# A change to a kernel

A Trainium2 kernel in raw Bass. Each change is traced through the code before it is run; then its result is given, and at the end why.

## The inputs

From the reference program:

~~~python
D_MODEL = 1024
BATCH = 1
SEQ = 512
DEPTH = 2
HEAD_DIM = 64
A_HEADS = 8
B_HEADS = 4
DILATED_CONFIGS = ((128, 1), (512, 4), (2048, 16))
MAX_WINDOW = 2048
Q_BLOCK = 128
A_WIDTH = A_HEADS * HEAD_DIM
B_QK_WIDTH = B_HEADS * 2 * HEAD_DIM
B_V_WIDTH = B_HEADS * 2 * HEAD_DIM
ATTN_IN = 3 * A_WIDTH + 2 * B_QK_WIDTH + B_V_WIDTH
ATTN_OUT = A_WIDTH + B_V_WIDTH
ATTN_SPLITS = (A_WIDTH, 2 * A_WIDTH, 3 * A_WIDTH, 3 * A_WIDTH + B_QK_WIDTH, 3 * A_WIDTH + 2 * B_QK_WIDTH)
LRU_WIDTH = D_MODEL
LRU_BLOCKS = 8
LRU_BLOCK_WIDTH = LRU_WIDTH // LRU_BLOCKS
LRU_C = 8.0
REC_CONV = 4
FFN_DIM = 3 * D_MODEL
FFN_CONV = 3
N_EVEN = (DEPTH + 1) // 2
N_ODD = DEPTH // 2
NORM_EPS = 1e-6
NEG_INF = -1e30
CHUNK = 64
A_HEADS_2 = 4
A_W = A_HEADS_2 * HEAD_DIM
A_LEFT_CHUNKS = 8
A_MAX_REL = 128
B_Q_LORA = 256
B_KV_LORA = 128
B_NOPE = 64
B_ROPE = 32
B_V = 64
ROPE_THETA = 10000.0
C_HEADS = 4
C_W = C_HEADS * HEAD_DIM
FORGET_BIAS_MEAN = 3.0
CONV_CH = 256
CONV_K = 31
N_BRANCH = 4
def setup_inputs(seed=0):
    out = dict(first_inputs(seed))
    for name, value in second_inputs(seed + 1).items():
        if name != "x":
            out[name + "_2"] = value
    return out
def setup_inputs(seed=0):
    import zlib
    import numpy as np
    out = dict(_drawn_inputs(seed))
    spreads = {}
    factors = {'a_q_norm': 8.0,
     'a_k_norm': 8.0,
     'b_q_norm': 3.624,
     'b_k_norm': 3.981,
     'b_sub_norm': 3.399,
     'b_lam_q1': 8.0,
     'rec_norm': 4.439,
     'rec_gate_a_b': 8.0,
     'rec_gate_x_b': 8.0,
     'ffn_conv_b': 4.51,
     'b_gate_2': 8.0,
     'rel_bias_2': 5.346,
     'g_q_lat_2': 8.0,
     'g_kv_lat_2': 8.0,
     'b_dw_2': 4.952,
     'g_conv_ln_2': 9.099,
     'b_conv_ln_2': 26.928,
     'b_forget_2': 34.472,
     'g_ffn_2': 2.755}
    for name, (base, spread) in spreads.items():
        noise = np.random.default_rng([zlib.crc32(name.encode()), seed]).standard_normal(out[name].shape)
        drawn = base * np.exp(spread * noise) if base else spread * noise
        out[name] = __import__('jax').numpy.asarray(drawn.astype(out[name].dtype))
    for name, factor in factors.items():
        out[name] = (out[name] * factor).astype(out[name].dtype)
    return out
~~~

## The kernel

This version passes the check below. Parts that the changes do not touch are left out, as marked.

~~~python
import math
from contextlib import ExitStack
import numpy as np
import concourse.bass as bass
from concourse import mybir
F32 = mybir.dt.float32
F32R = mybir.dt.float32r
I32 = mybir.dt.int32
ALU = mybir.AluOpType
ACT = mybir.ActivationFunctionType
P = 128
S = 512
NB = 4
# ... lines 14 to 17 left out
LAG = 2
# ... lines 19 to 24 left out
    def tick(self, *events, by=1):
        self.n += by
        for event in events:
            self.at[event] = self.n
        return self.sem, by
class Blank:
    def then_inc(self, sem, by):
        pass
    def wait_ge(self, sem, value):
        pass
# ... lines 35 to 41 left out
    def wait_ge(self, signal, event=None):
        value = signal.n if event is None else signal.at[event] if self.counted else signal.at.get(event, 0)
        if self.seen.get(signal, 0) < value:
            self.seen[signal] = value
            self.on.wait_ge(signal.sem, value)
# ... lines 47 to 71 left out
    rope = np.zeros((P, 4), np.float32)
# ... lines 73 to 88 left out
def program(nc, x_in, small_in, fixed_in, heads_in, rel_in, pos_in, out):
    lay, nsmall = small_layout()
    ctx = ExitStack()
    with ctx:
# ... lines 93 to 104 left out
        with nc.sbuf_tensor("att", [P, 32, S], F32) as att:
# ... lines 106 to 114 left out
        tmp = sb("tmp", [P, 10, S])
# ... lines 116 to 121 left out
        hb = sb("hb", [P, 16])
        banks = [ctx.enter_context(nc.psum_tensor(f"ps{i}", [P, S], F32)) for i in range(8)]
# ... lines 124 to 137 left out
        sp8, s1, s2, s3, s4 = (spb[:, i, :] for i in range(5))
        def col(name, i=0, p0=0, p1=P):
            at = lay[name][0] + i
            return small[p0:p1, at:at + 1]
# ... lines 142 to 149 left out
        product = signal("product")
        mean = signal("mean")
        score, turned, mixed = signal("score"), signal("turned"), signal("mixed")
# ... lines 153 to 160 left out
        inverse = signal("inverse")
        scaled = signal("scaled")
        least = signal("least")
        weight = signal("weight")
        resid = signal("resid")
        taps = signal("taps")
        vec = signal("vec")
        step = signal("step")
# ... lines 169 to 188 left out
        def mat(name, layer, c0, kn=8, segs=None, lead=()):
            return [(name, (layer,) + lead, P * k, segs or [(c0, c0 + P)]) for k in range(kn)]
# ... lines 191 to 200 left out
        def attention_steps(stage, units, beside, behind=None):
            n_blocks = NB * units
            steps, later = [], []
            late = None
            for n in range(n_blocks + LAG):
                due, later = later[:1], later[1:]
# ... lines 207 to 212 left out
                if n >= LAG:
                    steps.append(("turn", n - LAG))
                    if late is not None:
                        steps.append(("mix", late))
                        later += ends_of(stage, late)
                        late = None
                    steps.append(("unturn", n - LAG))
# ... lines 220 to 232 stand in the diff
            return stage == "first" and u >= 4
# ... lines 234 to 248 left out
        after = unit_steps(3)
        parts0 = [[after[0], ("qk_root", 2), ("qk_norm", 2)], [after[1]], [after[2]], [after[3], ("qk_turn", 2)]]
        for p, after in ((3, unit_steps(4)), (4, unit_steps(5)), (5, vb_steps(0))):
# ... lines 252 to 254 left out
        for i, part in enumerate(parts0):
            beside0.setdefault(0 if i < 2 else i - 1 if i < 6 else i - 2, []).extend(part)
        last_vb = vb_steps(1)
        beside0[22] = [last_vb[0], ("qk_root", 7), ("qk_norm", 7)]
        beside0[23] = [("qk_turn", 7), last_vb[1]]
# ... lines 260 to 267 stand in the diff
        def qk_ready(n):
# ... lines 269 to 296 stand in the diff
            return range(NB * u, NB * u + NB)
# ... lines 298 to 307 stand in the diff
        rows = scratch.rearrange("h (p c) -> (h p) c", c=16)
        def tensor(T):
            pe = T.on
            free = [None] * 8
            ring = {"banks": [5, 6, 7], "i": -1}
# ... lines 313 to 319 left out
            def linear(bank, group, specs, rhs, operand, k0=0, k1=None, between=None):
                k1 = len(specs) if k1 is None else k1
# ... lines 322 to 347 left out
            def root(m):
                T.wait_ge(summed, (m, 7))
                T.wait_ge(ready, "ones")
                wait_bank(7)
                sum_over(7, ("root", m), one1024, [tmp[:, 0, :]])
                free[7] = (rooted, ("root", m))
            def root_by_token(m):
                T.wait_ge(inverse, ("root", m))
                wait_bank(7)
                for b in range(NB):
                    t = pe.matmul(banks[7][:, b:b + 1], rt[0:1, P * b:P * b + P], ones[0:1, 3, 0:1], start=True, stop=True)
                t.then_inc(*mean.tick(("by_token", m)))
                free[7] = (vec, ("by_token", m))
# ... lines 361 to 553 left out
            def rec_0(c):
                bg, bx = 2 * (c % 2), 2 * (c % 2) + 1
                linear(bg, ("rec_g", c), mat("rec_w_in", 0, P * c), xr, x_chunk(2))
                free[bg] = (act, ("rec_g", c))
                if c == 0:
                    root(2)
                linear(bx, ("rec_x", c), mat("rec_w_in", 0, 1024 + P * c), xr, x_chunk(2))
                free[bx] = (taps, ("rec", c))
            def rec_1(c):
# ... lines 563 to 583 stand in the diff
                va_segs = [(512, 768), (1696, 1952)]
                def plain(key, c0=0, segs=None):
                    bk = next_bank(key)
                    linear(bk, key, mat("w_in_2", L, c0, segs=segs), xr, x_chunk(m))
                    return bk
                def c_head(n, c0):
                    bk = plain(("c_head", L, n), c0)
                    free[bk] = (scaled, ("c_head", L, n))
                def gated(n, c):
                    b1, b2 = next_bank(("gate", L, n, c)), next_bank(("proj", L, n, c))
                    linear(b1, ("gate", L, n, c), mat("w_gate_2", L, 1024 * n + P * c), xr, x_chunk(m))
                    free[b1] = (act, ("gate", L, n, c))
                    linear(b2, ("proj", L, n, c), [("w_branch_2", (L, n), P * k, [(P * c, P * c + P)]) for k in range(2)],
                           [y[L, 2 * n], y[L, 2 * n + 1]], lambda k: T.wait_ge(low, ("y", L, 2 * n + k)))
                    free[b2] = (vec, ("gated", L, n, c))
                values(("va2", L), mat("w_in_2", L, 0, segs=va_segs), xr, m, 0)
# ... lines 600 to 611 stand in the diff
                        for which, (lhs, parts) in enumerate(((one256, (0, 1)), (one128, (2,)))):
                            bk = next_bank(("latent_norm", L, which))
                            for n in parts:
                                T.wait_ge(squared, ("latent", L, n))
# ... lines 616 to 737 left out
        def scalar(A):
# ... lines 739 to 745 left out
            def weights(group, k0=0):
                for n in opens.get((group, k0), ()):
                    while high_done["n"] < min(n + NPAIR, NSLAB):
                        slab_high(high_done["n"])
                        high_done["n"] += 1
# ... lines 751 to 777 left out
            def root(m):
                A.wait_ge(mean, ("root", m))
                A.wait_ge(ready, "ones")
                if m > 1:
                    A.wait_ge(inverse, ("root", m - 1))
                ac.activation(tmp[:, 3, :], banks[7][:], ACT.Sqrt, bias=eps, scale=1.0).then_inc(*rooted.tick(("root", m)))
# ... lines 784 to 831 left out
            def values_out(group, event, bank0, dst):
                for b in (1, 3):
                    A.wait_ge(product, (group, "block", b))
                    copy(dst(b), banks[bank0 + b][:], event + (b,), scale=rtok[:, b:b + 1])
# ... lines 836 to 850 left out
            for what, a in steps0:
# ... lines 852 to 877 left out
                elif what == "submean":
# ... lines 879 to 881 left out
                    ac.activation(tmp[:, 2, :], banks[3][:], ACT.Sqrt, bias=eps,
                                  scale=1.0).then_inc(*rooted.tick(("sub", a)))
# ... lines 884 to 896 left out
            def network(L, m):
                bc = lay["ffn_conv_b"][0] + 48 * L
                wc = lay["ffn_conv_w"][0] + 144 * L
                for part in range(2):
                    for c in range(12 * part, 12 * part + 12):
                        for half in range(2):
# ... lines 903 to 909 left out
                            ac.activation(tmp[:, 4 + j % 6, :], banks[j % 6][:], ACT.Identity,
                                          bias=small[:, bc + ch:bc + ch + 1],
                                          scale=small[:, wc + 3 * ch + 2:wc + 3 * ch + 3]).then_inc(
# ... lines 913 to 925 left out
                            square_chunk(m + 1, o - 1)
# ... lines 927 to 976 stand in the diff
            network(1, 3)
            A.wait_ge(vec, "angles")
            ac.activation(rp[64:128, :], tmp[64:128, 4, :], ACT.Sin).then_inc(*act.tick("rope"))
            def hybrid(L):
                m = 4 + 2 * L
                def gated(n, c, i):
                    weights(("gate", L, n, c))
                    weights(("proj", L, n, c))
                    A.wait_ge(scaled, ("gate", L, n, c))
                    if i >= 2:
                        A.wait_ge(vec, ("gated_sum", L, i - 2))
# ... lines 988 to 1001 stand in the diff
                    elif what == "latent_norms":
                        for which in range(2):
                            A.wait_ge(mean, ("latent", L, which))
                            ac.activation(tmp[:, 4 + which, :], banks[bank_of["latent_norm", L, which]][:], ACT.Sqrt,
                                          bias=eps, scale=1.0).then_inc(*rooted.tick(("latent", L, which)))
# ... lines 1007 to 1024 left out
                    elif what == "b_query":
                        weights(("b_query", L, a))
                        A.wait_ge(product, ("b_query", L, a))
                        copy(att[0:64, 8 + a, :], banks[bank_of["b_query", L, a]][0:64, :], ("b_query", L, a))
                    elif what == "d_input":
                        c, half = a
                        weights(("d", L, c, half))
                        if half:
                            A.wait_ge(scaled, ("d", L, c))
                            ac.activation(tmp[:, 8 + c, :], banks[bank_of["d", L, c, 1]][:], ACT.Tanh, scale=0.5).then_inc(
                                *act.tick(("d", L, c)))
                    elif what == "c_head":
                        weights(("c_head", L, a))
                    elif what == "gated":
                        gated(*a, 8 * a[0] + a[1])
                    elif what == "conv_var":
                        for c in range(2):
                            A.wait_ge(vec, ("centred", L, c))
                            ac.activation(tmp[:, 1 + c, :], dcon[:, c, :], ACT.Square).then_inc(*squared.tick(("conv", L, c)))
                    elif what == "conv_norm":
                        A.wait_ge(mean, ("conv_var", L))
                        ac.activation(tmp[:, 4, :], banks[0][:], ACT.Sqrt, bias=eps, scale=1.0).then_inc(
                            *rooted.tick(("conv", L)))
                    elif what == "conv_out":
                        for c in range(2):
                            A.wait_ge(vec, ("normed", L, c))
                            ac.activation(tmp[:, 8 + c, :], dcon[:, c, :], ACT.Silu, bias=col("b_conv_ln", 2 * L + c),
                                          scale=col("g_conv_ln", 2 * L + c)).then_inc(*act.tick(("silu", L, c)))
# ... lines 1053 to 1058 left out
                    elif what == "tap" and a[0] == 1 and a[1]:
# ... lines 1060 to 1064 left out
                        ac.activation(z, uu[:, c, 0:S - n], ACT.Copy, scale=col("w_dw", 62 * L + 31 * c + 30 - n)).then_inc(
# ... lines 1066 to 1070 left out
                    elif what == "mix":
                        A.wait_ge(mixed, (L, a))
                        take_high(y[L, a][0], banks[4][:], ("y", L, a))
                for c in range(8):
                    gated(3, c, 24 + c)
                    A.wait_ge(vec, ("gated_sum", L, 24 + c))
                    take_high(hid[:, c, :], att[:, 8 + c, :], ("merged", L, c))
                m = 5 + 2 * L
                for o in range(8):
                    weights(("w_o", L, o))
# ... lines 1081 to 1109 left out
        def vector(V):
            ve = V.on
            def chain(t):
                t.then_inc(*step.tick())
# ... lines 1114 to 1142 left out
            def residuals(at, group, m, name=None):
# ... lines 1144 to 1156 left out
            def root(m):
                V.wait_ge(rooted, ("root", m))
                ve.reciprocal(rt[:], tmp[:, 3, :]).then_inc(*inverse.tick(("root", m)))
            def scale(bank, group, m, event):
                V.wait_ge(product, group)
                V.wait_ge(inverse, ("root", m))
                ve.tensor_tensor(banks[bank][:], banks[bank][:], rt[:], ALU.mult).then_inc(*scaled.tick(event))
            def by_token(m, last_use):
                V.wait_ge(mean, ("by_token", m))
                for event in last_use:
                    V.wait_ge(moved, event)
                ve.tensor_copy(rtok, banks[7][:, 0:NB]).then_inc(*vec.tick(("by_token", m)))
            def values_out(group, event, bank0, dst):
                for b in (0, 2):
                    V.wait_ge(product, (group, "block", b))
                    ve.tensor_scalar(dst(b), banks[bank0 + b][:], rtok[:, b:b + 1], None, ALU.mult).then_inc(
                        *vec.tick(event + (b,)))
# ... lines 1174 to 1318 left out
            def log1p_exp_neg(dst, e_in, x2, r):
# ... lines 1320 to 1333 left out
                V.wait_ge(step)
            def softplus():
# ... lines 1336 to 1338 left out
                V.wait_ge(step)
                ve.tensor_tensor(s2, apar, s1, ALU.max).then_inc(*vec.tick("softplus_in"))
                V.wait_ge(act, "softplus")
                log1p_exp_neg(sp8, s2, s3, s4)
# ... lines 1343 to 1349 stand in the diff
                wc = lay["ffn_conv_w"][0] + 144 * L
                for part in range(2):
                    for c in range(12 * part, 12 * part + 12):
                        for half in range(2):
# ... lines 1354 to 1363 left out
                            ve.scalar_tensor_tensor(
                                out=b[:, 2:S], in0=ps[:, 0:S - 2], scalar=small[:, wc + 3 * ch:wc + 3 * ch + 1],
                                in1=b[:, 2:S], op0=ALU.mult, op1=ALU.add).then_inc(*taps.tick(("up", L, c, half)))
                        g, v = tmp[:, 4 + 2 * c % 6, :], tmp[:, 4 + (2 * c + 1) % 6, :]
                        V.wait_ge(act, ("gelu", L, c))
                        V.wait_ge(taps, ("up", L, c, 1))
# ... lines 1370 to 1372 left out
                        softplus()
# ... lines 1374 to 1384 stand in the diff
                    chain(ve.scalar_tensor_tensor(out=xc[:, n:S], in0=ps[:, 0:S - n], scalar=col("rec_conv_w", 4 * c + 3 - n),
                                                  in1=xc[:, n:S], op0=ALU.mult, op1=ALU.add))
                    V.wait_ge(step)
                ve.scalar_tensor_tensor(out=xc[:, 3:S], in0=ps[:, 0:S - 3], scalar=col("rec_conv_w", 4 * c),
                                        in1=xc[:, 3:S], op0=ALU.mult, op1=ALU.add).then_inc(*taps.tick(("rec", c)))
                if c >= 2:
                    V.wait_ge(product, ("rec_i", c - 2))
# ... lines 1392 to 1430 stand in the diff
            V.wait_ge(l_pos, "pos")
            V.wait_ge(l_common, "common")
            chain(ve.tensor_copy(kk, rp[r64, :].bitcast(I32)))
            V.wait_ge(step)
            chain(ve.tensor_scalar(ang, kk, ropec[r64, 0:1], None, ALU.mult))
            V.wait_ge(step)
            chain(ve.tensor_scalar(kk, ang, 1.0 / (2 * math.pi), ropec[r64, 1:2], ALU.mult, ALU.add))
            V.wait_ge(step)
# ... lines 1439 to 1452 left out
            def hybrid(L):
                m = 4 + 2 * L
                def c_head(n):
                    V.wait_ge(product, ("c_head", L, n))
                    V.wait_ge(inverse, ("root", m))
                    ve.scalar_tensor_tensor(out=att[:, n, :], in0=banks[bank_of["c_head", L, n]][:],
                                            scalar=-0.125 if n % 4 < 2 else 1.0, in1=rt[:], op0=ALU.mult,
                                            op1=ALU.mult).then_inc(*scaled.tick(("c_head", L, n)))
                def rotate(bank, dst, i):
                    a, b = tmp[64:96, 4 + 2 * (i % 2), :], tmp[64:96, 5 + 2 * (i % 2), :]
                    V.wait_ge(act, "rope")
                    ve.tensor_tensor(a, banks[bank][96:128, :], rp[96:128, :], ALU.mult)
                    chain(ve.tensor_tensor(b, banks[bank][64:96, :], rp[64:96, :], ALU.mult))
                    V.wait_ge(step)
                    return ve.tensor_tensor(dst, a, b, ALU.add)
                def gated(n, c, i):
                    g, acc = tmp[:, 6 + i % 2, :], att[:, 8 + c, :]
                    scale(bank_of["gate", L, n, c], ("gate", L, n, c), m, ("gate", L, n, c))
                    V.wait_ge(act, ("gate", L, n, c))
                    V.wait_ge(product, ("proj", L, n, c))
                    t = ve.tensor_tensor(g if n else acc, g, banks[bank_of["proj", L, n, c]][:], ALU.mult)
                    if n:
                        t.then_inc(*vec.tick(("gated", L, n, c)))
                        V.wait_ge(vec, ("gated", L, n, c))
                        V.wait_ge(vec, ("gated_sum", L, i - 8))
                        ve.tensor_tensor(acc, acc, g, ALU.add).then_inc(*vec.tick(("gated_sum", L, i)))
# ... lines 1479 to 1497 stand in the diff
                        r = tmp[:, 4 + a, :]
                        V.wait_ge(rooted, ("latent", L, a))
                        chain(ve.reciprocal(r, r))
                        if a == 0:
                            chain(ve.tensor_scalar(gl, small[:, ql:ql + 2], -(96.0 ** -0.5), None, ALU.mult))
                        V.wait_ge(step)
                        for n in ((0, 1), (2,))[a]:
                            g, b = (col("g_kv_lat", L) if a else gl[:, n:n + 1]), att[:, 8 + n, :]
                            V.wait_ge(squared, ("latent", L, n))
# ... lines 1507 to 1518 left out
                            ve.tensor_copy(att[0:64, 12 + a, :], banks[bank_of["b_key", L, a]][0:64, :]).then_inc(
                                *vec.tick(("b_key", L, a)))
                    elif what == "b_values":
                        V.wait_ge(product, ("b_values", L, 0))
                        ve.tensor_copy(att[:, 20, :], banks[bank_of["b_values", L, 0]][:]).then_inc(*vec.tick(("b_values", L, 0)))
# ... lines 1524 to 1528 left out
                    elif what == "d_input":
                        c, half = a
                        if half:
# ... lines 1532 to 1534 left out
                            ve.scalar_tensor_tensor(out=uu[:, c, :], in0=tmp[:, 8 + c, :], scalar=1.0,
                                                    in1=banks[bank_of["d", L, c, 0]][:], op0=ALU.add, op1=ALU.mult).then_inc(
# ... lines 1537 to 1539 left out
                                                    op1=ALU.mult).then_inc(*vec.tick(("u", L, c)))
                    elif what == "c_head":
                        c_head(a)
                    elif what == "gated":
                        gated(*a, 8 * a[0] + a[1])
                    elif what == "conv_mean":
                        for c in range(2):
                            V.wait_ge(mean, ("conv_mean", L))
                            if c:
                                V.wait_ge(pool, ("conv", L, 1, 30))
                            ve.tensor_tensor(dcon[:, c, :], dcon[:, c, :], banks[4][:], ALU.subtract).then_inc(
# ... lines 1551 to 1614 left out
                            unturn(L, a, 1)
                    elif what == "mix":
                        take_low(y[L, a], banks[4][:], ("y", L, a))
                for c in range(8):
                    gated(3, c, 24 + c)
                    take_low((hid[:, c, :], hid[:, 16 + c, :]), att[:, 8 + c, :], ("merged", L, c))
                m = 5 + 2 * L
                residuals((0, 1, 2, 3) * 2, ("w_o", L), m)
                for part in range(2):
                    for c in range(16 * part, 16 * part + 16):
                        if c == 0:
                            root(m)
                        b = tmp[:, 4 + c % 6, :]
                        V.wait_ge(product, ("up2", L, c))
                        V.wait_ge(inverse, ("root", m))
# ... lines 1630 to 1643 left out
        def gpsimd(G):
# ... lines 1645 to 1650 left out
            def weights(group, k0=0):
                for n in opens.get((group, k0), ()):
                    while low_done["n"] < min(n + NPAIR, NSLAB):
                        slab_low(low_done["n"])
                        low_done["n"] += 1
# ... lines 1656 to 1659 left out
            def rec_3(c):
                q = tmp[:, 4 + c % 4, :]
                G.wait_ge(vec, ("rec_scan", c))
                G.wait_ge(act, ("rec_g", c))
                gp.tensor_tensor(q, att[:, 8 + c, :], att[:, c, :], ALU.mult).then_inc(*pool.tick(("rec_h", c)))
            def rec_4(c):
                q = tmp[:, 4 + c % 4, :]
                G.wait_ge(high, ("rec_y", c))
# ... lines 1668 to 1681 stand in the diff
                for o, k0, k1 in rec_early.get(c, ()):
                    weights(("rec_out", o), k0)
# ... lines 1684 to 1691 stand in the diff
                    elif what == "d_input":
                        weights(("d", L) + a)
                    elif what == "rope":
# ... lines 1695 to 1714 left out
        def sync(Y):
# ... lines 1716 to 1721 left out
            def until(group, k0=0):
                if (group, k0) in opens:
                    n = opens[group, k0][-1] + NPAIR + NRAW
                    while fetched["n"] < min(n, NSLAB):
                        fetch(fetched["n"])
                        fetched["n"] += 1
# ... lines 1728 to 1744 left out
            for what, a in steps0:
# ... lines 1746 to 1749 left out
                elif what == "out":
                    until(("attn_out", a[0]), a[1])
                elif what == "score" and a % NB == 0 and a // NB + 1 < 8:
# ... lines 1753 to 1760 stand in the diff
                            Y.wait_ge(vec, ("rel", L if u else L - 1, 0 if u else 1, k))
# ... lines 1762 to 1867 left out
    weights = np.zeros((NSLAB, P, SLAB), np.float32)
    for i, at, width, (name, lead, k0, segs) in pieces:
# ... lines 1870 to 1881 left out
~~~

## The check

Each version is built for the chip and then run in the instruction-level simulator with its race detector on. The run must end, and the outputs must be finite and agree with the reference within bounds. A version can fail by a data race, a semaphore race, a deadlock, NaN or inf, wrong values, a read of memory that it has not written, or a refusal by the build. The simulator fills memory that was never written with NaN and refuses most reads of bytes that still belong to an earlier tile. The race detector takes semaphore waits and drains, with what follows from them, as order. Queue order serves between TensorE's matmuls and transposes, except in the row-tile case below; on another engine it does not order a compute instruction's write after an earlier compute instruction's read, whatever the distance. It also counts as data races, when nothing orders them, two engines on one PSUM bank and 32-partition quadrant, reads included; two matmuls from different row tiles of one tiling mode into one bank and quadrant; and two Pool instructions in which different Q7 cores both read or both write the same 16 partitions, the cores being counted from each operand's start partition. A wait on an engine's compute instruction covers its earlier compute instructions. Most reads of SBUF or PSUM bytes last written under another tensor's name are refused, padding included.

## Change 1, to the kernel above

~~~diff
--- before.py
+++ after.py
@@ -220,13 +220,11 @@
                     if (n - LAG) % NB == NB - 1:
                         late = (n - LAG) // NB
                 steps += (behind or {}).get(n, [])
-            if late is not None:
-                steps.append(("mix", late))
-                later += ends_of(stage, late)
-            if later:
-                n = n_blocks + LAG
-                steps += later[:1] + beside[n] + later[1:2] + beside[n + 1] + later[2:] + beside[n + 2]
-            return steps
+            n = n_blocks + LAG
+            steps += later + beside.get(n, []) + [("mix", late)]
+            for i, what in enumerate(ends_of(stage, late)):
+                steps += ([] if i > 1 else beside[n + 1 + i]) + [what]
+            return steps + beside.get(n + 3, [])
         def ends_of(stage, u):
             return [("submean", u), ("subrec", u), ("subnorm", u), ("sublow", u)] if stage == "first" and u >= 4 else []
         def is_lam(stage, u):
@@ -260,8 +258,8 @@
         beside0[24], beside0[25] = last_vb[2:3], last_vb[3:]
         out_banks = (5, 6, 7, 0, 1, 2, 4, 3)
         early0 = {26: [(0, 0, 4)], 27: [(1, 0, 4)], 28: [(0, 4, 5), (1, 4, 5)], 29: [(2, 0, 5)],
-                  31: [(0, 5, 6), (1, 5, 6), (2, 5, 6)], 32: [(3, 0, 5)], 33: [(4, 0, 5)],
-                  34: [(3, 5, 6), (4, 5, 6)] + [(o, 6, 7) for o in range(5)], 35: [(5, 0, 7)], 36: [(7, 0, 7)]}
+                  31: [(0, 5, 6), (1, 5, 6), (2, 5, 6)], 32: [(3, 0, 5)], 33: [(4, 0, 3)],
+                  34: [(4, 3, 5)] + [(o, 6, 7) for o in range(3)], 35: [(3, 5, 7), (4, 5, 7)], 36: [(5, 0, 7)], 37: [(7, 0, 7)]}
         for n, v in early0.items():
             beside0[n] = [("out", a) for a in v]
         steps0 = attention_steps("first", 8, beside0)
@@ -269,28 +267,28 @@
             return pairs.index((n // 4, n % 4 // 2)), n % 2
         forget = ["gather"] + [None] * 5 + ["f0", "f1", "f2", "f3", "f4", "back"] + [None] * 5 + ["sums"]
         tap_list = [("tap", (c, n)) for n in range(31) for c in range(2)]
-        c_heads = {4: 1184, 6: 1440, 5: 1312, 7: 1568}
-        beside2 = {0: [("latent", 0), ("latent", 1)], 1: [("latent", 2)], 2: [("latent_norms", 0), ("rope", 0)],
-                   3: [("latent_parts", 1), ("c_head", 4)], 4: [("c_head", 6), ("latent_parts", 0)],
-                   5: [("b_key", 0), ("b_key", 1), ("b_values", 0)],
-                   6: [("b_query", 0), ("b_query", 1), ("b_key", 2), ("b_key", 3)], 7: [("d_input", (0, 0))],
-                   8: [("d_input", (0, 1))], 9: [("b_query", 2), ("b_query", 3)], 10: [("d_input", (1, 0))],
-                   11: [("d_input", (1, 1))], 12: [("gated", (0, 0))], 13: [("c_head", 5)], 14: [("c_head", 7)]}
-        for n, g in enumerate([(0, c) for c in range(1, 8)] + [(1, c) for c in range(4)]):
-            beside2[15 + n] = [("gated", g)]
+        c_heads = {0: 0, 1: P, 2: 2 * P, 3: 3 * P, 4: 1184, 6: 1440, 5: 1312, 7: 1568}
+        before2 = [("latent", 0), ("by_token", 0), ("latent", 1), ("latent", 2), ("c_head", 0), ("latent_norms", 0),
+                   ("latent_parts", 1), ("latent_parts", 0), ("c_head", 1), ("c_head", 2), ("c_head", 3)]
+        beside2 = {0: [("rope", 0)], 1: [("b_key", 0), ("b_key", 1), ("b_values", 0)], 2: [("c_head", 4)],
+                   3: [("b_query", 0), ("b_query", 1)], 4: [("d_input", (0, 0))], 5: [("d_input", (0, 1))], 6: [("c_head", 6)],
+                   7: [("b_key", 2), ("b_key", 3), ("b_query", 2)], 8: [("b_query", 3), ("d_input", (1, 0))],
+                   9: [("d_input", (1, 1))], 10: [("c_head", 5)], 11: [("c_head", 7)]}
+        for n, g in enumerate([(0, c) for c in range(8)] + [(1, c) for c in range(7)]):
+            beside2[12 + n] = [("gated", g)]
         behind2 = {}
         for i, f in enumerate(forget):
             if f:
                 behind2.setdefault(4 + i * 8 // len(forget), []).append(("forget", f))
-        for i, f in enumerate(tap_list[:44]):
-            behind2.setdefault(12 + i * 14 // 44, []).append(f)
-        steps2 = attention_steps("second", 6, beside2, behind2)
-        rest = tap_list[44:]
-        for i, g in enumerate([(1, c) for c in range(4, 8)] + [(2, 0)]):
+        for i, f in enumerate(tap_list[:50]):
+            behind2.setdefault(10 + i * 16 // 50, []).append(f)
+        steps2 = before2 + attention_steps("second", 6, beside2, behind2)
+        rest = tap_list[50:]
+        for i, g in enumerate([(1, 7), (2, 0), (2, 1)]):
             steps2 += rest[4 * i:4 * i + 4] + [("gated", g)]
         for c, what in enumerate(["conv_mean", "conv_var", "conv_norm", "conv_out"]):
-            steps2 += [("gated", (2, 1 + c)), (what, 0)]
-        steps2 += [("gated", (2, c)) for c in range(5, 8)]
+            steps2 += [("gated", (2, 2 + c)), (what, 0)]
+        steps2 += [("gated", (2, c)) for c in range(6, 8)]
         def first_slot(u):
             return [2 * u % 4, (2 * u + 1) % 4] if u < 4 else [u % 4]
         def blocks_of(u):
@@ -298,10 +296,9 @@
         tslots = [btab[:, 0, :], btab[:, 1, :], tmp[:, 8, :], tmp[:, 9, :]]
         def rel_table(k):
             return tmp[:, 1 + k, :]
-        rec_banks = (0, 1, 2, 3, 6, 7, 4, 5)
-        rec_early = {7: [(o, 0, 3) for o in (0, 1, 4, 5)],
-                     8: [(o, 3, 4) for o in (0, 1, 4, 5)] + [(2, 0, 4), (3, 0, 4)],
-                     9: [(o, 4, 6) for o in range(6)], 10: [(o, 6, 7) for o in range(6)]}
+        rec_first = {8: [(0, 0, 3), (1, 0, 3)]}
+        rec_early = {8: [(o, 0, 3) for o in range(2, 6)], 9: [(o, 3, 5) for o in range(6)],
+                     10: [(o, 5, 6) for o in range(6)]}
         lat = [hi_lo(hid, 12 + n) for n in range(3)]
         uu = att[:, 22:24, :]
         dcon = att[:, 28:30, :]
@@ -563,21 +560,25 @@
                 pair = hi_lo(hid, 8 + c % 2)
                 for bank, name, gate in ((4, "rec_a", "rec_gate_a_w"), (5, "rec_i", "rec_gate_x_w")):
                     linear(bank, (name, c), [(gate, (0, c), 0, [(0, P)])], [pair], lambda k: T.wait_ge(low, ("rec_x", c)))
-                    free[bank] = (act, (name, c))
+                free[4], free[5] = (act, ("rec_a", c)), (vec, ("rec_g", c))
             def rec_out(o, k0, k1):
-                linear(rec_banks[o], ("rec_out", o), mat("rec_w_out", 0, P * o),
+                linear(o, ("rec_out", o), mat("rec_w_out", 0, P * o),
                        [(hid[:, c, :], hid[:, 8 + c, :]) for c in range(8)],
                        lambda k: T.wait_ge(pool, ("rec_y", k)), k0, k1)
-            for c in range(12):
+            for c in range(13):
                 if c < 8:
                     rec_0(c)
+                for o, k0, k1 in rec_first.get(c, ()):
+                    rec_out(o, k0, k1)
                 if 0 <= c - 1 < 8:
                     rec_1(c - 1)
                 for o, k0, k1 in rec_early.get(c, ()):
                     rec_out(o, k0, k1)
+            for c in (6, 7):
+                free[c] = (vec, ("rec_v", c))
             for o in range(8):
-                rec_out(o, 7 if o < 6 else 0, 8)
-                free[rec_banks[o]] = (resid, ("rec", o))
+                rec_out(o, 6 if o < 6 else 0, 8)
+                free[o] = (resid, ("rec", o))
             network(1, 3)
             def hybrid(L):
                 m = 4 + 2 * L
@@ -600,12 +601,10 @@
                 for b in range(NB):
                     free[b] = (moved if b % 2 else vec, ("va2", L, b))
                 root(m)
-                c_head(0, 0)
-                root_by_token(m)
-                for n in range(1, 4):
-                    c_head(n, P * n)
                 for what, a in steps2:
-                    if what == "latent":
+                    if what == "by_token":
+                        root_by_token(m)
+                    elif what == "latent":
                         bk = plain(("latent", L, a), (768, 896, 1024)[a])
                         free[bk] = (scaled, ("latent", L, a))
                     elif what == "latent_norms":
@@ -927,50 +926,69 @@
                     if part:
                         square_chunk(m + 1, 7)
             network(0, 1)
-            def rec_0(c):
-                weights(("rec_g", c))
-                if c == 0:
-                    root(2)
-                weights(("rec_x", c))
-                bg, bx = 2 * (c % 2), 2 * (c % 2) + 1
+            def rec_gate(c):
                 A.wait_ge(scaled, ("rec_g", c))
-                ac.activation(att[:, c, :], banks[bg][:], ACT.Gelu_apprx_tanh).then_inc(*act.tick(("rec_g", c)))
+                ac.activation(att[:, c, :], banks[2 * (c % 2)][:], ACT.Gelu_apprx_tanh).then_inc(*act.tick(("rec_g", c)))
+            def rec_in(c):
                 A.wait_ge(scaled, ("rec_x", c))
-                ac.activation(att[:, 8 + c, :], banks[bx][:], ACT.Identity, bias=col("rec_conv_b", c),
+                ac.activation(att[:, 8 + c, :], banks[2 * (c % 2) + 1][:], ACT.Identity, bias=col("rec_conv_b", c),
                               scale=col("rec_conv_w", 4 * c + 3)).then_inc(*act.tick(("rec_x", c)))
+            def rec_high(c):
                 A.wait_ge(taps, ("rec", c))
                 take_high(hi_lo(hid, 8 + c % 2)[0], att[:, 8 + c, :], ("rec_x", c))
             def ring(c):
                 return tuple(att[:, 20 + (3 * c + i) % 12, :] for i in range(3))
             def rec_1(c):
-                r, gi, u = ring(c)
-                weights(("rec_a", c))
-                weights(("rec_i", c))
+                e, t, gi = ring(c)
                 A.wait_ge(product, ("rec_a", c))
                 if c >= 4:
                     A.wait_ge(vec, ("rec_scan", c - 4))
-                ac.activation(r, banks[4][:], ACT.Tanh, bias=hb[:, c:c + 1], scale=0.5).then_inc(*act.tick(("rec_a", c)))
+                ac.activation(e, banks[4][:], ACT.Tanh, bias=hb[:, c:c + 1], scale=0.5).then_inc(*act.tick(("rec_a", c)))
                 A.wait_ge(product, ("rec_i", c))
-                ac.activation(gi, banks[5][:], ACT.Tanh, bias=hb[:, 8 + c:9 + c], scale=0.5).then_inc(*act.tick(("rec_i", c)))
+                ac.activation(banks[5][:], banks[5][:], ACT.Tanh, bias=hb[:, 8 + c:9 + c], scale=0.5).then_inc(
+                    *act.tick(("rec_i", c)))
                 A.wait_ge(vec, "softplus")
                 A.wait_ge(act, ("rec_a", c))
-                ac.activation(r, r, ACT.Tanh, bias=sp8[:, c:c + 1], scale=sp8[:, c:c + 1]).then_inc(*act.tick(("rec_t", c)))
-                A.wait_ge(act, ("rec_t", c))
-                ac.activation(u, r, ACT.Sqrt).then_inc(*act.tick(("rec_u", c)))
+                ac.activation(t, e, ACT.Tanh, bias=sp8[:, c:c + 1], scale=sp8[:, c:c + 1]).then_inc(*act.tick(("rec_t", c)))
+            def rec_2(tiles):
+                for c in tiles:
+                    e = ring(c)[0]
+                    A.wait_ge(act, ("rec_t", c))
+                    ac.activation(e, e, ACT.Exp, bias=s1[:, c:c + 1], scale=s1[:, c:c + 1]).then_inc(*act.tick(("rec_e", c)))
+                for c in tiles:
+                    if c >= 2:
+                        A.wait_ge(vec, ("rec_v", c - 2))
+                    ac.activation(banks[6 + c % 2][:], ring(c)[1], ACT.Sqrt, scale=0.25).then_inc(*act.tick(("rec_u", c)))
             def rec_4(c):
                 A.wait_ge(pool, ("rec_h", c))
                 take_high(hid[:, c, :], tmp[:, 4 + c % 4, :], ("rec_y", c))
-            for c in range(12):
-                if 0 <= c - 4 < 8:
-                    rec_4(c - 4)
+            roots_of = {3: (0, 1), 5: (2, 3), 7: (4, 5), 8: (6,), 9: (7,)}
+            for c in range(13):
                 if c < 8:
-                    rec_0(c)
+                    weights(("rec_g", c))
+                if c == 0:
+                    root(2)
+                rec_2(roots_of.get(c, ()))
+                if 0 <= c - 5 < 8:
+                    rec_4(c - 5)
+                if c < 8:
+                    weights(("rec_x", c))
+                    rec_gate(c)
+                for o, k0, k1 in rec_first.get(c, ()):
+                    weights(("rec_out", o), k0)
+                if 0 <= c - 1 < 8:
+                    weights(("rec_a", c - 1))
+                    weights(("rec_i", c - 1))
+                if c < 8:
+                    rec_in(c)
                 if 0 <= c - 1 < 8:
                     rec_1(c - 1)
+                if c < 8:
+                    rec_high(c)
                 for o, k0, k1 in rec_early.get(c, ()):
                     weights(("rec_out", o), k0)
             for o in range(8):
-                weights(("rec_out", o), 7 if o < 6 else 0)
+                weights(("rec_out", o), 6 if o < 6 else 0)
                 if o:
                     square_chunk(3, o - 1)
             square_chunk(3, 7)
@@ -988,14 +1006,13 @@
                     ac.activation(tmp[:, 6 + i % 2, :], banks[bank_of["gate", L, n, c]][:], ACT.Sigmoid,
                                   bias=col("b_gate", 32 * L + 8 * n + c)).then_inc(*act.tick(("gate", L, n, c)))
                 weights(("va2", L))
-                weights(("c_head", L, 0))
+                weights(("latent", L, 0))
                 root(m)
-                A.wait_ge(vec, ("by_token", m))
-                values_out(("va2", L), ("va2", L), 0, lambda b: att[:, 16 + b, :])
-                for n in range(1, 4):
-                    weights(("c_head", L, n))
                 for what, a in steps2:
-                    if what == "latent":
+                    if what == "by_token":
+                        A.wait_ge(vec, ("by_token", m))
+                        values_out(("va2", L), ("va2", L), 0, lambda b: att[:, 16 + b, :])
+                    elif what == "latent":
                         weights(("latent", L, a))
                         A.wait_ge(scaled, ("latent", L, a))
                         ac.activation(att[:, 11 + a, :], att[:, 8 + a, :], ACT.Square).then_inc(*squared.tick(("latent", L, a)))
@@ -1343,7 +1360,9 @@
                 chain(ve.scalar_tensor_tensor(out=sp8, in0=s1, scalar=0.0, in1=sp8, op0=ALU.max, op1=ALU.add))
                 V.wait_ge(step)
                 ga0, gx0 = lay["rec_gate_a_b"][0], lay["rec_gate_x_b"][0]
-                ve.tensor_scalar(sp8, sp8, 2.0, None, ALU.mult)
+                chain(ve.tensor_scalar(sp8, sp8, 2.0, None, ALU.mult))
+                V.wait_ge(step)
+                ve.tensor_scalar(s1, sp8, -2.0, None, ALU.mult)
                 ve.tensor_scalar(hb[:, 0:8], small[:, ga0:ga0 + 8], 0.5, None, ALU.mult)
                 ve.tensor_scalar(hb[:, 8:16], small[:, gx0:gx0 + 8], 0.5, None, ALU.mult).then_inc(*vec.tick("softplus"))
             def network(L, m):
@@ -1374,11 +1393,8 @@
                     residuals((0, 1, 2, 3) * 2, ("down", L, part), m + 1 if part else None)
             network(0, 1)
             def rec_0(c):
-                bg, bx = 2 * (c % 2), 2 * (c % 2) + 1
+                bx = 2 * (c % 2) + 1
                 xc, ps = att[:, 8 + c, :], banks[bx]
-                if c == 0:
-                    root(2)
-                scale(bg, ("rec_g", c), 2, ("rec_g", c))
                 scale(bx, ("rec_x", c), 2, ("rec_x", c))
                 V.wait_ge(act, ("rec_x", c))
                 for n in (1, 2):
@@ -1392,39 +1408,36 @@
                 take_low(hi_lo(hid, 8 + c % 2), xc, ("rec_x", c))
             def ring(c):
                 return tuple(att[:, 20 + (3 * c + i) % 12, :] for i in range(3))
-            def rec_2(c):
-                r, gi, u = ring(c)
-                xc, q = att[:, 8 + c, :], tmp[:, 4 + c % 4, :]
-                V.wait_ge(act, ("rec_t", c))
-                if c >= 4:
-                    V.wait_ge(pool, ("rec_y", c - 4))
-                chain(ve.tensor_scalar(q, r, -1.0, -1.0, ALU.mult, ALU.add))
+            def rec_1(c):
                 V.wait_ge(act, ("rec_i", c))
-                ve.scalar_tensor_tensor(out=gi, in0=gi, scalar=1.0, in1=xc, op0=ALU.add, op1=ALU.mult)
+                V.wait_ge(taps, ("rec", c))
+                ve.scalar_tensor_tensor(out=ring(c)[2], in0=banks[5][:], scalar=1.0, in1=att[:, 8 + c, :], op0=ALU.add,
+                                        op1=ALU.mult).then_inc(*vec.tick(("rec_g", c)))
+            def rec_3(c):
+                e, t, gi = ring(c)
+                V.wait_ge(act, ("rec_u", c))
+                V.wait_ge(vec, ("rec_g", c))
+                ve.tensor_tensor(gi, gi, banks[6 + c % 2][:], ALU.mult).then_inc(*vec.tick(("rec_v", c)))
+                chain(ve.scalar_tensor_tensor(out=t, in0=e, scalar=1.0, in1=t, op0=ALU.add, op1=ALU.mult))
+                V.wait_ge(vec, ("rec_v", c))
+                ve.scalar_tensor_tensor(out=gi, in0=e, scalar=1.0, in1=gi, op0=ALU.add, op1=ALU.mult).then_inc(
+                    *vec.tick(("rec_w", c)))
                 V.wait_ge(step)
-                chain(ve.reciprocal(q, q))
+                chain(ve.tensor_scalar(t, t, -1.0, 1.0, ALU.mult, ALU.add))
+                V.wait_ge(vec, ("rec_w", c))
                 V.wait_ge(step)
-                V.wait_ge(act, ("rec_u", c))
-                ve.scalar_tensor_tensor(out=u, in0=u, scalar=-1.0, in1=q, op0=ALU.mult, op1=ALU.mult).then_inc(
-                    *vec.tick(("rec_v", c)))
-                V.wait_ge(vec, ("rec_v", c))
-                ve.scalar_tensor_tensor(out=q, in0=r, scalar=1.0, in1=q, op0=ALU.subtract, op1=ALU.mult).then_inc(
-                    *vec.tick(("rec_q", c)))
-            def rec_3(c):
-                r, gi, u = ring(c)
-                xc, q = att[:, 8 + c, :], tmp[:, 4 + c % 4, :]
-                V.wait_ge(vec, ("rec_q", c))
-                chain(ve.tensor_tensor(gi, gi, u, ALU.mult))
-                V.wait_ge(step)
-                ve.tensor_tensor_scan(xc, q, gi, 0.0, ALU.mult, ALU.add).then_inc(*vec.tick(("rec_scan", c)))
+                ve.tensor_tensor_scan(att[:, 8 + c, :], t, gi, 0.0, ALU.mult, ALU.add).then_inc(*vec.tick(("rec_scan", c)))
             for c in range(12):
-                if 0 <= c - 3 < 8:
-                    rec_3(c - 3)
-                if 0 <= c - 2 < 8:
-                    rec_2(c - 2)
+                if c == 0:
+                    root(2)
+                if 0 <= c - 4 < 8:
+                    rec_3(c - 4)
                 if c < 8:
+                    scale(2 * (c % 2), ("rec_g", c), 2, ("rec_g", c))
                     rec_0(c)
-            residuals(rec_banks, ("rec_out",), 3, ("rec",))
+                if 0 <= c - 1 < 8:
+                    rec_1(c - 1)
+            residuals(range(8), ("rec_out",), 3, ("rec",))
             network(1, 3)
             r64 = slice(64, 128)
             ang, kk = tmp[r64, 4, :], tmp[r64, 5, :]
@@ -1479,19 +1492,18 @@
                     else:
                         t.then_inc(*vec.tick(("gated", L, n, c), ("gated_sum", L, i)))
                 root(m)
-                c_head(0)
-                by_token(m, [("va", 1), ("va", 3), ("vb", 1, 1)] if L == 0 else [("va2", 0, 1), ("va2", 0, 3)])
-                V.wait_ge(vec, ("by_token", m))
-                values_out(("va2", L), ("va2", L), 0, lambda b: att[:, 16 + b, :])
-                for n in range(1, 4):
-                    c_head(n)
                 b_forget = col("b_forget", L, 0, 4)
                 fx = tmp[0:4, 3, :]
                 cx, cn, ce, ca, cb, cs = (fgt[:, k, :] for k in range(6))
                 ql = lay["g_q_lat"][0] + 2 * L
                 for what, a in steps2:
-                    if what == "latent":
+                    if what == "by_token":
+                        by_token(m, [("va", 1), ("va", 3), ("vb", 1, 1)] if L == 0 else [("va2", 0, 1), ("va2", 0, 3)])
+                        V.wait_ge(vec, ("by_token", m))
+                        values_out(("va2", L), ("va2", L), 0, lambda b: att[:, 16 + b, :])
+                    elif what == "latent":
                         V.wait_ge(product, ("latent", L, a))
+                        V.wait_ge(inverse, ("root", m))
                         ve.tensor_tensor(att[:, 8 + a, :], banks[bank_of["latent", L, a]][:], rt[:], ALU.mult).then_inc(
                             *scaled.tick(("latent", L, a)))
                     elif what == "latent_parts":
@@ -1668,14 +1680,17 @@
                 gp.tensor_tensor(hid[:, 8 + c, :], q, hid[:, c, :].bitcast(F32), ALU.subtract).then_inc(
                     *pool.tick(("rec_y", c)))
             through(("rec_g", 0))
-            for c in range(12):
-                if 0 <= c - 4 < 8:
-                    rec_4(c - 4)
-                if 0 <= c - 3 < 8:
-                    rec_3(c - 3)
+            for c in range(13):
                 if c < 8:
                     weights(("rec_g", c))
+                if 0 <= c - 5 < 8:
+                    rec_4(c - 5)
+                if 0 <= c - 4 < 8:
+                    rec_3(c - 4)
+                if c < 8:
                     weights(("rec_x", c))
+                for o, k0, k1 in rec_first.get(c, ()):
+                    weights(("rec_out", o), k0)
                 if 0 <= c - 1 < 8:
                     weights(("rec_a", c - 1))
                     weights(("rec_i", c - 1))
@@ -1684,8 +1699,6 @@
             for L in range(2):
                 through(("va2", L))
                 weights(("va2", L))
-                for n in range(4):
-                    weights(("c_head", L, n))
                 for what, a in steps2:
                     if what == "latent":
                         weights(("latent", L, a))
@@ -1753,8 +1766,6 @@
                     first_tables(a // NB + 1)
             for L in range(2):
                 until(("va2", L))
-                for n in range(4):
-                    until(("c_head", L, n))
                 def rel_load(u):
                     for k in range(2):
                         if L or u:
~~~

### Trace

1. The hunks, in order.
 - `attention_steps`: new tail, `later`, `beside[n]`, mix, then the ends.
 - `early0`: the `out` pieces are split and moved.
 - `before2`, `beside2`, `behind2`, `steps2`: hybrid order. `gated` moves to 12+n, taps start at 10, c_heads 0..3 become steps.
 - `rec_first`, `rec_early`; `rec_out` uses bank `o`.
 - Tensor: `free[5]` becomes `(vec, ("rec_g", c))`; banks 6 and 7 wait on `rec_v`; `by_token` becomes a step.
 - Scalar: `rec_*` split; Tanh in place in bank 5, Exp in place in `e`, Sqrt into banks 6/7.
 - Vector: `s1 = -2*sp8`, new `rec_1`/`rec_3`; `latent` gains an `inverse` wait.
 - Pool: 13 trips, `rec_first`. Pool and sync: the c_head prologues go.

2. Tail. First stage: n = 32+2 = 34, and `early0` holds 34, 35, 36 and 37. Unit 6 mixes at n=30, so its four ends fall at 31, 32, 33 and in `later`, before `beside[34]` with k=6. `("out",(7,0,7))` at 37 follows `sublow` of unit 7. Second stage: n = 26, `ends_of` is empty, and `beside2.get(26)` is (1,6), so no KeyError. The k ranges of out 0..5 and 7 join without gaps.

3. Recurrence arithmetic. With t = tanh(sp8(1+e)), the old code gave a = (1-t)/(1+t) and input factor sqrt(t)/(1+t). Now Exp gives a = exp(-2·sp8(1+e)), and 1+a = 2/(1+t). Then `1-(1+a)t` = (1-t)/(1+t), and sqrt(t/4)·(1+a) = sqrt(t)/(1+t). Both agree.

4. `s1` is rewritten after `V.wait_ge(step)`, and scalar reads it after `A.wait_ge(vec, "softplus")`, whose tick is on a later vector instruction. Initialised and ordered.

5. Ring of four tiles: `rec_1(4)` on scalar waits `rec_scan` 0 before writing `e`. `gi` is now written by vector after `V.wait_ge(act, ("rec_i", c))`, which follows that same wait. The scan of tile c-4 is therefore before it.

6. Banks 6/7: Sqrt of tile 2 waits `rec_v` 0, the vector read of bank 6. Tile 1's first write of bank 7 comes after scalar's own read in `root(2)`. That is same-engine write after read, but `A.wait_ge(scaled, ("rec_g", c))` follows `inverse`, which follows `rooted`. PE takes 6 and 7 only after `rec_v` 6 and 7. The Trainium skill calls two engines in one bank and quadrant a collision; these waits keep them apart. Each vector instruction here has one PSUM tensor input.

7. The removed `V.wait_ge(pool, ("rec_y", c - 4))` guarded `q = tmp[:, 4+c%4, :]`. Is Pool's `rec_h(4)` write ordered after Pool's own `rec_y(0)` read? `rec_4(3)` on Pool waits `high` of `rec_y` 3, which scalar issues after waiting `rec_h(3)`. That wait covers `rec_y(0)`, an earlier Pool instruction. Ordered.

8. Deadlock in the recurrence. Scalar trip 5 (tiles 2,3) needs `rec_v` 0 and 1, vector trips 4 and 5; vector trip 5 needs `rec_u` 1 from scalar trip 3. Trip 7 needs `rec_v` 2 and 3, vector trips 6 and 7, with `rec_u` 3 from trip 5. Trip 9 needs `rec_v` 5 and `rec_t` 7 of trip 8. `rec_first` at 8 needs `rec_y` 0..2, Pool trips 5..7. Last, `rec_y` 7 is in trip 12 of 13. No cycle among these.

9. Hybrid start. `latent` 0 waits the added `inverse`. The squares att 11..13 are read for `latent_norms` before b_key writes att 12..15, since the b_key product depends on the latent parts. Scalar's Sqrt into `tmp[:,4]` after the Sin read is ordered by Sin, the later squares, PE's mean, then `A.wait_ge(mean, ...)`.

10. Gated order. `acc = att[:, 8 + c, :]`, and gated(0,c) writes it directly. The queries of the latent heads live there too: `copy(att[0:64, 8 + a, :], ...)` for `b_query` a. Which units still read att[10] and att[11]? `linear(... [y[L, 2*n], y[L, 2*n+1]] ...)` together with `take_low(y[L, a], ...)` ties units 0,1 to branch 0, 2,3 to branch 1 and 4,5 to branch 2. Previously b_query 0,1 came at step 6 and 2,3 at step 9, while c_heads 5,7 came at 13 and 14. So latent heads 0,1 fit unit 2, steps 8..11, and heads 2,3 fit unit 3, steps 12..15. The score body is left out, so this is inferred from the timings.

11. Before: (0,0) at 12 wrote att[8], (0,1) at 15 wrote att[9], (0,2) at 16 wrote att[10]; the last came just after step 15. Now `beside2[12 + n]` gives (0,0) at 12, (0,1) at 13, (0,2) at 14 and (0,3) at 15. Steps 12 and 13 touch att[8] and att[9], finished with unit 2. Step 14 writes att[10] while unit 3 still has step 15 to score.

12. Does a wait hold that write back? The vector path is `scale` (product gate, `inverse`), then `V.wait_ge(act, ("gate", ...))`, then `V.wait_ge(product, ("proj", L, 0, 2))`, then the write of all 512 columns into `acc`. Proj waits on y[L,0] and y[L,1]; mix 1 falls at step 10, long past. No printed wait names score 15. PE issues score 15 after the step 14 matmuls, so it reads att[10] for its last query block while vector may be writing or has written it.

13. Could a block hold only one head, so that head 2 is done after step 13? `rel_load` and `rel_table` go by k in two per unit and `unturn(L, a, 1)` names a second half, so each block seems to carry both heads over NB=4 query blocks. The score body is left out, so this remains inference.

14. Other moves: b_key, b_query and c_head steps stay ahead of steps 8, 12 and 16; taps at 10 follow d_input(1,1) at 9. (1,0) at 20 follows mix 3 at 18. Most of the tap code is left out.

15. Weighing: the recurrence closes, its riskiest access being the Sqrt into banks 6/7, closed by `A.wait_ge(vec, ("rec_v", c - 2))`. The earlier `gated` steps overwrite query tile att[10] before the last score block of its unit, with no printed wait between. The forecast is an unordered vector write against PE's read; the numbers would be wrong too, but the detector would meet the race first.

Verdict before the run: it fails with a data race (chance of passing: 36 in 100).

### Result

The version failed with a data race.

~~~text
RaceCondition: Single-core race (core 0)
WRITE(att) without proper synchronization with prior op READ(att) which is PE instruction #6386, but this WRITE is only synchronized with PE instructions through #6375.
Prior Instruction I-17390 :  PE Matmult wait:S[least]>=93 out=[dt.float32@ps0_set:[[512, 128], [1, 512]]] in=[dt.float32@att_set+7168:[[16384, 96], [1, 512]], dt.float32@att_set+5504:[[16384, 96], [1, 128]]] start_tensor_calc=True stop_tensor_calc=True tile_size=(128, 128) tile_position=(0, 0)  update:S[score]++1
Current Instruction I-7119 : DVE TensorTensor wait:S[product]>=313 out=[dt.float32@att_set+5120:[[16384, 128], [1, 512]]] in=[dt.float32@tmp_set+3072:[[5120, 128], [1, 512]], dt.float32@ps5_set:[[512, 128], [1, 512]]] op=AluOpType.mult  update:S[vec]++1
~~~

## Trying a fix

Steps 11 and 12 found this. Offset 5120 is att[10], written by gated(0,2); PE #6386 reads its last query block at 5504, with key att[14] at 7168. The product wait reaches only #6375. Step 16 is the earliest safe place; (0,3) at 15 must move likewise.

~~~diff
--- before.py
+++ after.py
@@ -275,6 +275,6 @@
                    7: [("b_key", 2), ("b_key", 3), ("b_query", 2)], 8: [("b_query", 3), ("d_input", (1, 0))],
                    9: [("d_input", (1, 1))], 10: [("c_head", 5)], 11: [("c_head", 7)]}
-        for n, g in enumerate([(0, c) for c in range(8)] + [(1, c) for c in range(7)]):
-            beside2[12 + n] = [("gated", g)]
+        for n, g in enumerate([(0, c) for c in range(8)] + [(1, c) for c in range(5)]):
+            beside2[12 + n if n < 2 else 14 + n] = [("gated", g)]
         behind2 = {}
         for i, f in enumerate(forget):
@@ -285,5 +285,5 @@
         steps2 = before2 + attention_steps("second", 6, beside2, behind2)
         rest = tap_list[50:]
-        for i, g in enumerate([(1, 7), (2, 0), (2, 1)]):
+        for i, g in enumerate([(1, 5), (1, 6), (1, 7), (2, 0), (2, 1)]):
             steps2 += rest[4 * i:4 * i + 4] + [("gated", g)]
         for c, what in enumerate(["conv_mean", "conv_var", "conv_norm", "conv_out"]):
~~~

PE issues the proj matmuls of (0,2) and (0,3) after score 15, so vector's product wait covers the query reads. The gated order, hence the weight order, stays; (1,4) lands at 26, the last step the tail takes, and the twelve leftover taps fit the first three of five slices. The risk is a fault hidden behind this one, in the left-out score or tap code or in layer 1. Chance of passing: 77 in 100.

The patched version passed the check.

The run confirms that later seats for (0, 2) and (0, 3) end the race; the patched version was not run on a chip. It cures the fault by issue order, adding no wait. "Step 16 is the earliest safe place" and "(0,3) at 15 must move likewise" guess at left-out lines: seat 15 was not tried. `beside2` leaves steps 14 and 15 empty, (0, 2) to (1, 3) are back at the steps they had in the starting kernel, and (1, 5) and (1, 6) go to the list after the attention steps. Step 26 is the last one filled, not the last that the tail takes: it also takes `beside.get(n + 3)`, which is step 29 here. A wait on `score` before `acc` is written might serve instead. It was not tried, and whether score 15 needs vector work that comes after that write lies in left-out lines; if it does, the wait would deadlock.

## Why change 1 failed

The deciding rule is the check's: semaphore waits make order between engines, and a wait on PE covers only what PE issued up to the instruction waited on. In the starting kernel (0, 2) stood at step 16, so its `proj` followed the last score of unit 3. A chip could be harmed: the Trainium skill (The Big Picture) says engines synchronise only through semaphores, and the queries may be overwritten before they are read.

The trace in hindsight. Steps 10 to 12 decided it, and they hold: the message names the access they point to.

Step 10's head-to-unit map, inferred from the timings, and step 13's reading that a block carries both heads both turn on the left-out score body. The result settles that head 2's fourth block may be still unread when the write is free to run. Step 15's "the numbers would be wrong too" was not tested; the report ends at the race. The patch leaves the recurrence, which steps 3 to 8 cleared, as change 1 wrote it, and the patched version passes.

To carry over. When steps that reuse a buffer are moved earlier in an interleaved schedule, set each step's number beside the last step that reads its tile, and check that the semaphore the writer waits on is raised by that read, by a later compute instruction on the reading engine if the read is a compute instruction too, or by work that other waits order after the read.
